# A change to a kernel

A Trainium2 kernel in Tile. Each change is traced through the code before it is run; then its result is given, and at the end why.

## The inputs

From the reference program:

~~~python
D_MODEL = 1024
BATCH = 1
SEQ = 512
DEPTH = 2
N_MIXERS = 2
N_ATTN_LAYERS = (DEPTH + 1) // 2
N_MLSTM_LAYERS = DEPTH // 2
DIL_CONFIGS = ((128, 1), (512, 4), (2048, 16))
N_GROUPS = len(DIL_CONFIGS)
ATTN_HEADS = 8
ATTN_HEAD_DIM = 128
ATTN_WIDTH = ATTN_HEADS * ATTN_HEAD_DIM
ATTN_IN_WIDTH = N_GROUPS * 3 * ATTN_WIDTH
ROT_DIM = ATTN_HEAD_DIM // 4
ROPE_THETA = 500000.0
BLOCK = 128
MLSTM_HEADS = 8
MLSTM_QK_DIM = D_MODEL // 2 // MLSTM_HEADS
MLSTM_V_DIM = D_MODEL // MLSTM_HEADS
QK_WIDTH = MLSTM_HEADS * MLSTM_QK_DIM
MLSTM_IN_WIDTH = 2 * QK_WIDTH + 2 * D_MODEL + 2 * MLSTM_HEADS
MLSTM_CHUNK = 64
CONV_WIDTH = 4
D_FF = -(-8 * D_MODEL // (3 * 256)) * 256
RMS_EPS = 1e-6
kernel_name = 'hybrid_dilated_attn_mlstm'
_drawn_inputs = setup_inputs
def setup_inputs(seed: int = 0) -> dict:
    key = jax.random.key(seed)
    ks = jax.random.split(key, 20)
    def dense(k, shape, fan_in):
        return jax.random.normal(k, shape, jnp.float32) * (fan_in ** -0.5)
    def gain(k, shape):
        return 1.0 + 0.05 * jax.random.normal(k, shape, jnp.float32)
    x = jax.random.normal(ks[0], (BATCH, SEQ, D_MODEL), jnp.float32)
    offset = jax.random.randint(ks[1], (BATCH, 1), 0, 4096, dtype=jnp.int32)
    positions = offset + jnp.arange(SEQ, dtype=jnp.int32)[None, :]
    return {
        'x': x,
        'positions': positions,
        'attn_norm': gain(ks[2], (N_ATTN_LAYERS, D_MODEL)),
        'attn_w_in': dense(ks[3], (N_ATTN_LAYERS, D_MODEL, ATTN_IN_WIDTH), D_MODEL),
        'attn_w_out': dense(ks[4], (N_ATTN_LAYERS, ATTN_WIDTH, D_MODEL), ATTN_WIDTH),
        'mlstm_norm': gain(ks[5], (N_MLSTM_LAYERS, D_MODEL)),
        'mlstm_w_in': dense(ks[6], (N_MLSTM_LAYERS, D_MODEL, MLSTM_IN_WIDTH), D_MODEL),
        'mlstm_conv_w': dense(ks[7], (N_MLSTM_LAYERS, CONV_WIDTH, 2 * QK_WIDTH), CONV_WIDTH),
        'mlstm_conv_b': 0.02 * jax.random.normal(ks[8], (N_MLSTM_LAYERS, 2 * QK_WIDTH), jnp.float32),
        'mlstm_ig_bias': 0.1 * jax.random.normal(ks[9], (N_MLSTM_LAYERS, MLSTM_HEADS), jnp.float32),
        'mlstm_fg_bias': 3.0 + 0.1 * jax.random.normal(ks[10], (N_MLSTM_LAYERS, MLSTM_HEADS), jnp.float32),
        'mlstm_head_gain': gain(ks[11], (N_MLSTM_LAYERS, D_MODEL)),
        'mlstm_w_out': dense(ks[12], (N_MLSTM_LAYERS, D_MODEL, D_MODEL), D_MODEL),
        'ffn_norm': gain(ks[13], (DEPTH, D_MODEL)),
        'ffn_w_in': dense(ks[14], (DEPTH, D_MODEL, 2 * D_FF), D_MODEL),
        'ffn_w_out': dense(ks[15], (DEPTH, D_FF, D_MODEL), D_FF),
        'final_norm': gain(ks[16], (D_MODEL,)),
    }
def setup_inputs(seed=0):
    import zlib
    import numpy as np
    out = dict(_drawn_inputs(seed))
    spreads = {}
    factors = {'attn_norm': 2.711,
     'mlstm_conv_b': 4.767,
     'mlstm_ig_bias': 200.0,
     'mlstm_fg_bias': 32.08,
     'mlstm_head_gain': 5.13}
    for name, (base, spread) in spreads.items():
        noise = np.random.default_rng([zlib.crc32(name.encode()), seed]).standard_normal(out[name].shape)
        drawn = base * np.exp(spread * noise) if base else spread * noise
        out[name] = jnp.asarray(drawn.astype(out[name].dtype))
    for name, factor in factors.items():
        out[name] = (out[name] * factor).astype(out[name].dtype)
    return out
~~~

## The kernel

This version passes the check below. Parts that the changes do not touch are left out, as marked.

~~~python
import itertools
import math
from contextlib import ExitStack
import numpy as np
import concourse.bass as bass
import concourse.tile as tile
from concourse import mybir
from concourse._compat import with_exitstack
F32 = mybir.dt.float32
F32R = mybir.dt.float32r
I32 = mybir.dt.int32
AF = mybir.ActivationFunctionType
ALU = mybir.AluOpType
AX = mybir.AxisListType
P = 128
SEQ = 512
D = 1024
KC = D // P
TB = SEQ // P
HEADS = 8
D_FF = 2816
FC = D_FF // P
EPS = 1e-6
NEG = -1e30
QK_SCALE = 128.0 ** -0.5
TWO_PI = 2.0 * math.pi
ROUND = 1.5 * 2.0 ** 23
# ... lines 28 to 30 left out
PT_BUFS = 4
W_BUFS = 3
SPLITS = [(0, 0), (0, 1), (1, 0)]
K_ID, K_MA, K_M2, K_GA, K_GB, K_MC, K_MB, K_INV, K_SGN, K_END = (
    0, 128, 384, 512, 640, 768, 772, 776, 777, 778)
def shape_constants():
# ... lines 37 to 49 left out
    c[:, K_INV] = np.tile(inv, 8)
    c[:, K_SGN] = np.where(np.arange(P) % 32 < 16, -1.0, 1.0)
    return c
@with_exitstack
def tile_hybrid_dilated_attn_mlstm(
# ... lines 55 to 57 left out
):
# ... lines 59 to 61 left out
    def pool(stack, name, **kw):
        return stack.enter_context(tc.tile_pool(name=name, bufs=1, **kw))
# ... lines 64 to 66 left out
    ps = pool(ctx, "psum", space=bass.MemoryType.PSUM)
    def tap(name, ap):
        if dbg is not None and name in dbg:
            nc.sync.dma_start(dbg[name], ap.bitcast(F32) if ap.dtype == F32R else ap)
    cst = cp.tile([P, K_END], F32, name="cst")
# ... lines 72 to 77 left out
    attn_rows = cp.tile([KC, P], F32, name="attn_rows")
    nc.scalar.dma_start(attn_rows, attn_norm.rearrange("a (r p) -> (a r) p", p=P))
    ones = cp.tile([P, P], F32, name="ones")
    nc.vector.memset(ones, 1.0)
    warm = cp.tile([P, 1], F32, name="warm")
    nc.scalar.activation(warm, ones[:, 0:1], AF.Sin)
    cols = cp.tile([P, 80], F32, name="cols")
    rows = cp.tile([80 - KC, P], F32, name="rows")
    row_of = {"attn": 0}
    def load_rows():
        r0 = KC
        nc.gpsimd.dma_start(cst[:, P:], consts[:, P:])
        for key, src in (
            ("mlstm", mlstm_norm[0:1]), ("ffn", ffn_norm), ("head", mlstm_head_gain[0:1]),
            ("convb", mlstm_conv_b[0:1]), ("convw", mlstm_conv_w[0]),
        ):
            flat = src.rearrange("a (r p) -> (a r) p", p=P)
            n = flat.shape[0]
            row_of[key] = r0
            nc.gpsimd.dma_start(rows[r0 - KC:r0 - KC + n, :], flat)
            r0 += n
    def transpose_rows():
        tp = ps.tile([P, 512], F32, tag="t", name="rowsT", bufs=1)
        nc.tensor.transpose(tp[:, :80 - KC], rows, ident[:80 - KC, :80 - KC])
        nc.vector.tensor_copy(cols[:, KC:], tp[:, :80 - KC])
    def col(key, i):
        return cols[:, row_of[key] + i:row_of[key] + i + 1]
    later = []
    tick = [0]
    order = itertools.count()
    def defer(n, fn):
        later.append((tick[0] + n, next(order), fn))
    def advance():
        tick[0] += 1
        run_deferred(lambda t: t <= tick[0])
    def run_deferred(due=lambda t: True):
        while True:
            ready = sorted((e for e in later if due(e[0])), key=lambda e: e[:2])
            if not ready:
                return
            later.remove(ready[0])
            ready[0][2]()
    def acc_tile(name):
        return ps.tile([P, 512], F32, tag="acc", name=name, bufs=3)
    def rsqrt_newton(tp_pool, v, n, name, y=None):
        if y is None:
            y = tp_pool.tile([P, n], F32, tag="rs_y%d" % n, name=name + "_y", bufs=2)
        a = tp_pool.tile([P, n], F32, tag="rs_a%d" % n, name=name + "_a", bufs=2)
        nc.vector.tensor_single_scalar(a.bitcast(I32), v.bitcast(I32), 1, op=ALU.arith_shift_right)
        nc.vector.tensor_scalar(y.bitcast(I32), a.bitcast(I32), -1, 0x5F3759DF, op0=ALU.mult, op1=ALU.add)
        for _ in range(3):
            nc.vector.scalar_tensor_tensor(a, y, -0.5, y, op0=ALU.mult, op1=ALU.mult)
            nc.vector.tensor_tensor(a, a, v, op=ALU.mult)
            nc.vector.scalar_tensor_tensor(y, a, 1.5, y, op0=ALU.add, op1=ALU.mult)
        return y
    def load_chunk(src, shape, name):
        n = int(np.prod(shape[1:]))
        view = lambda t: t[:, :n].rearrange("p (a b) -> p a b", a=shape[1])
        raw = wp.tile([P, 1024], F32, tag="wraw", name=name + "_w", bufs=W_BUFS)
        if isinstance(src, list):
            w = n // shape[1] // len(src)
            for i, s in enumerate(src):
                nc.sync.dma_start(view(raw)[:, :, i * w:(i + 1) * w], s)
        else:
            nc.sync.dma_start(view(raw), src)
        return raw, n, view, name
    def split_chunk(chunk):
        raw, n, view, name = chunk
        hi = wp.tile([P, 1024], F32R, tag="whi", name=name + "_h", bufs=W_BUFS)
        lo = wp.tile([P, 1024], F32R, tag="wlo", name=name + "_l", bufs=W_BUFS)
        nc.scalar.activation(hi[:, :n], raw[:, :n], AF.Copy)
        nc.vector.tensor_tensor(lo[:, :n], raw[:, :n], hi[:, :n].bitcast(F32), op=ALU.subtract)
        return view(hi), view(lo)
    def split_weights(src, shape, name):
        return split_chunk(load_chunk(src, shape, name))
    def weight_chunk(w2d, ch, c0, n, name):
        rows = slice(ch * 4 * P, (ch * 4 + n) * P)
        if isinstance(w2d, list):
            src = [w[rows, c:c + P].rearrange("(k p) n -> p k n", p=P) for w, c in w2d]
        else:
            src = w2d[rows, c0:c0 + 256].rearrange("(k p) n -> p k n", p=P)
        return load_chunk(src, [P, n, 256], name)
    def split_act(hi, lo, src, gain):
        if gain is None:
            nc.scalar.activation(hi, src, AF.Copy)
            nc.vector.tensor_tensor(lo, src, hi.bitcast(F32), op=ALU.subtract)
        else:
            nc.scalar.activation(hi, src, AF.Copy, scale=gain)
            nc.vector.scalar_tensor_tensor(lo, src, gain, hi.bitcast(F32), op0=ALU.mult, op1=ALU.subtract)
    def x_tiles(name):
        hi = [xp.tile([P, SEQ], F32R, tag="xh%d" % k, name="%s_h%d" % (name, k)) for k in range(KC)]
        lo = [xp.tile([P, SEQ], F32R, tag="xl%d" % k, name="%s_l%d" % (name, k)) for k in range(KC)]
        return hi, lo
    def project(pairs, w2d, c0, nk, evac, name, hook=None, ready=()):
        hi, lo = pairs
        acc = [acc_tile("%s_%d" % (name, m)) for m in range(2)]
        for ch in range((nk + 3) // 4):
            n = min(4, nk - 4 * ch)
            whl = ready[ch] if ready else split_chunk(weight_chunk(w2d, ch, c0, n, "%s_k%d" % (name, ch)))
            for m in range(2):
                for k in range(n):
                    kk = 4 * ch + k
                    for a, b in SPLITS:
                        nc.tensor.matmul(
                            acc[m], whl[a][:, k, m * P:(m + 1) * P], (hi, lo)[b][kk],
                            start=(kk == 0 and (a, b) == SPLITS[0]),
                            stop=(kk == nk - 1 and (a, b) == SPLITS[-1]))
                if 4 * ch + n == nk:
                    if hook is not None and m == 0:
                        hook()
                    evac(m, acc[m])
            advance()
    def project_tokens(pairs, w2d, c0, evac, name, tok=lambda t, tb: t[:, tb * P:(tb + 1) * P]):
        acc = [acc_tile("%s_%d" % (name, m)) for m in range(2)]
        for ch in range(KC // 4):
            whl = split_chunk(weight_chunk(w2d, ch, c0, 4, "%s_k%d" % (name, ch)))
            for m in range(2):
                for i in range(2):
                    for k in range(4):
                        kk = ch * 4 + k
                        for a, b in SPLITS:
                            nc.tensor.matmul(
                                acc[m][:, i * 256:(i + 1) * 256],
                                tok(pairs[a][kk], 2 * m + i), whl[b][:, k, :],
                                start=(kk == 0 and i == 0 and (a, b) == SPLITS[0]),
                                stop=(kk == KC - 1 and (a, b) == SPLITS[-1]),
                                skip_group_check=True)
                if ch == KC // 4 - 1:
                    evac(m, acc[m])
            advance()
    def transpose_into(dst_ps, i, src, n=P):
        nc.tensor.transpose(dst_ps[:, i * n:(i + 1) * n], src, ident)
    def inverse_rms(v, name, box=None):
        r = npl.tile([P, TB], F32, tag="rtok", name=name + "r", bufs=2)
        rbc = npl.tile([P, SEQ], F32, tag="rbc", name=name + "rbc")
        parts = {}
        def finish():
            nc.vector.tensor_scalar(v, v, 1.0 / D, EPS, op0=ALU.mult, op1=ALU.add)
            rsqrt_newton(npl, v, TB, name + "r", r)
            dg = parts["dg"] = npl.tile([P, SEQ], F32, tag="ssum", name=name + "dg")
            for tb in range(TB):
                nc.vector.tensor_scalar(dg[:, tb * P:(tb + 1) * P], ident, r[:, tb:tb + 1], None, op0=ALU.mult)
        def hook():
            bp = ps.tile([P, 512], F32, tag="t", name=name + "bc", bufs=1)
            nc.tensor.matmul(bp, ones, parts["dg"], start=True, stop=True)
            nc.vector.tensor_copy(rbc, bp)
        if box is None:
            finish()
        else:
            box["finish"] = finish
        return rbc, r, hook
    w_in = attn_w_in[0]
    hp = pool(ctx, "h")
    npl = pool(ctx, "norm")
    h = [hp.tile([P, SEQ], F32, name="h%d" % k) for k in range(KC)]
    with ExitStack() as actx:
        ap = pool(actx, "attn")
        first_w = []
        def tok_tile(name):
            return ap.tile([P, 2, SEQ], F32, tag="qk", name=name, bufs=8)
        xt = {}
        for hf in range(2):
# ... lines 240 to 244 left out
            first_w.append(weight_chunk(w_in, hf, 0, 4, "first%d" % hf))
        pair = x_tiles("xa")
        banks = [("s", 2), ("o", 2), ("s", 2), ("o", 2), ("t", 1), ("acc", 3), ("s", 2), ("o", 2)]
        xps = {}
        def x_in(k):
            tag, bufs = banks[k]
            tp = xps[k] = ps.tile([P, 512], F32, tag=tag, name="xT%d" % k, bufs=bufs)
            for tb in range(TB):
                transpose_into(tp, tb, xt[k // 4, tb // 2][:, tb % 2, (k % 4) * P:(k % 4 + 1) * P])
            if k == 0:
                tp0 = ps.tile([P, 512], F32, tag="t", name="arT", bufs=1)
                nc.tensor.transpose(tp0[:, :KC], attn_rows, ident[:KC, :KC])
                nc.vector.tensor_copy(cols[:, :KC], tp0[:, :KC])
            split_act(pair[0][k], pair[1][k], tp, col("attn", k))
        def x_keep(k):
            nc.vector.tensor_copy(h[k], xps[k])
# ... lines 261 to 274 left out
        ss = ap.tile([P, 2, TB], F32, name="x_ss")
        for hf in range(2):
            for tb in range(TB):
                sq = npl.tile([P, SEQ], F32, tag="sq", name="x_sq", bufs=2)
                nc.scalar.activation(sq, xt[hf, tb // 2][:, tb % 2, :], AF.Square, accum_out=ss[:, hf, tb:tb + 1])
        v = npl.tile([P, TB], F32, tag="rs_v4", name="xv", bufs=2)
        nc.vector.tensor_tensor(v, ss[:, 0], ss[:, 1], op=ALU.add)
        rbc, rtok, bc_hook = inverse_rms(v, "x")
        rdil = ap.tile([P, TB], F32, name="rdil")
        def dilated_rstd():
            ex = ap.tile([P, TB, 4], F32, name="rdil_ex")
            nc.vector.tensor_tensor(ex, rtok.unsqueeze(2).to_broadcast([P, TB, 4]),
                                    cst[:, K_MC:K_MC + 4].unsqueeze(1).to_broadcast([P, TB, 4]), op=ALU.mult)
            tp = ps.tile([P, 512], F32, tag="t", name="rdil_ps", bufs=1)
            nc.tensor.matmul(tp[:, :16], cst[:, K_GA:K_GA + P], ex.rearrange("p b c -> p (b c)"),
                             start=True, stop=True)
            ex2 = ap.tile([P, 4, TB], F32, name="rdil_ex2")
            nc.vector.tensor_tensor(ex2, tp[:, :16].rearrange("p (b c) -> p c b", b=TB),
                                    cst[:, K_MB:K_MB + 4].unsqueeze(1).to_broadcast([P, 4, TB]), op=ALU.mult)
            nc.vector.tensor_reduce(rdil, ex2, axis=AX.X, op=ALU.add)
        defer(5, transpose_rows)
        defer(5, dilated_rstd)
        R = 32
        cosn = ap.tile([R, SEQ], F32, name="cosn")
        sinn = ap.tile([R, SEQ], F32, name="sinn")
        cosp = ap.tile([R, SEQ], F32, name="cosp")
        sinp = ap.tile([R, SEQ], F32, name="sinp")
        def permuted(t):
            return t.rearrange("p (j c) -> p c j", c=4)
        def grouped(t):
            return t.rearrange("p (c j) -> p c j", c=4)
        posi = ap.tile([R, SEQ], I32, tag="rt", name="posi", bufs=2)
        nc.gpsimd.dma_start(posi, positions[0:1, :].to_broadcast([R, SEQ]))
        load_rows()
        def rope_tables():
            ang = ap.tile([R, SEQ], F32, tag="p0", name="ang", bufs=2)
            nc.vector.tensor_copy(ang, posi)
            nc.vector.tensor_scalar(ang, ang, cst[:R, K_INV:K_INV + 1], None, op0=ALU.mult)
            n = ap.tile([R, SEQ], F32, tag="p0", name="turns", bufs=2)
# ... lines 314 to 328 left out
        def rotate(t, cos, sin):
            sh = ap.tile([R, 2, SEQ], F32, tag="rt", name="rot", bufs=2)
            nc.vector.stream_shuffle(sh, t[:R], shift)
            cb = cos.unsqueeze(1).to_broadcast([R, 2, SEQ])
            sb = sin.unsqueeze(1).to_broadcast([R, 2, SEQ])
            nc.gpsimd.tensor_tensor(t[:R], t[:R], cb, op=ALU.mult)
            nc.vector.tensor_tensor(sh, sh, sb, op=ALU.mult)
            nc.vector.tensor_tensor(t[:R], t[:R], sh, op=ALU.add)
        o_heads = [ap.tile([P, SEQ], F32, name="oT%d" % k) for k in range(HEADS)]
        def attention_pair(pr):
            nm = "a%d" % pr
            mx = ap.tile([P, 3, 2, 4], F32, tag="mx", name=nm + "mx", bufs=2)
            own = ap.tile([P, 2, 2, 2, 4], F32, tag="own", name=nm + "own", bufs=2)
            oth = ap.tile([P, 2, 2, 2, 4], F32, tag="oth", name=nm + "oth", bufs=2)
            p0, p12, pts, vt = {}, {}, {}, []
            def scores(g, i, q, k):
                if g == 0:
                    p0[i] = ap.tile([P, 7, P], F32, tag="p0", name="%sp0_%d" % (nm, i), bufs=2)
                    for b2 in range(2):
                        sp = ps.tile([P, 512], F32, tag="s", name="%ss0" % nm, bufs=2)
# ... lines 349 to 360 left out
                else:
                    if g == 1:
                        p12[i] = ap.tile([P, 8, P], F32, tag="p12", name="%sp12_%d" % (nm, i), bufs=2)
                    sp = ps.tile([P, 512], F32, tag="s", name="%ss%d" % (nm, g), bufs=2)
# ... lines 365 to 370 left out
            def exponentials():
                nc.vector.tensor_copy(own[:, 0, 0], mx[:, 0])
                nc.vector.tensor_tensor(own[:, 0, 1], mx[:, 1], mx[:, 2], op=ALU.max)
                nb = ap.tile([P, 2, 2, 4], F32, tag="nb", name=nm + "nb", bufs=2)
                nc.vector.tensor_scalar(nb, own[:, 0], -QK_SCALE, None, op0=ALU.mult)
                dn = ap.tile([P, 2, 2, 4], F32, tag="dn", name=nm + "dn", bufs=2)
# ... lines 377 to 388 left out
            def exchange(o):
# ... lines 390 to 392 left out
                ex = ap.tile([P, 2, 2, 4, 4], F32, tag="ex", name=nm + "ex", bufs=2)
# ... lines 394 to 398 left out
                xps = ps.tile([P, 512], F32, tag="t", name=nm + "xps", bufs=1)
                nc.tensor.matmul(xps[:, :64], perm, ex.rearrange("p s i b c -> p (s i b c)"), start=True, stop=True)
                ex2 = ap.tile([P, 4, 4, 4], F32, tag="ex2", name=nm + "ex2", bufs=2)
# ... lines 402 to 406 left out
            def weigh():
                exchange(0)
                exchange(1)
                cf = ap.tile([P, 16], F32, tag="cf", name=nm + "cf", bufs=2)
                ee = ap.tile([P, 2, 16], F32, tag="ee", name=nm + "ee", bufs=2)
# ... lines 412 to 431 left out
            def transposes(i):
                pts[i] = []
                for src, n0, n1 in ((p0[i], 0, 4), (p0[i], 4, 7), (p12[i], 0, 4), (p12[i], 4, 8)):
                    tp = ps.tile([P, 512], F32, tag="s", name=nm + "pT", bufs=2)
                    for j in range(n0, n1):
                        transpose_into(tp, j - n0, src[:, j, :])
                    t = ap.tile([P, 512], F32, tag="pt", name=nm + "pTs", bufs=PT_BUFS)
                    w = (n1 - n0) * P
                    nc.scalar.activation(t[:, :w], tp[:, :w], AF.Copy)
                    pts[i].append(t)
            def values(i):
                pt = pts[i]
                hs = slice(i * P, (i + 1) * P)
                op = ps.tile([P, 512], F32, tag="o", name=nm + "o", bufs=2)
# ... lines 446 to 458 left out
            for g in range(3):
                base = g * 3 * D + pr * 256
                qk = []
                for part in range(2):
                    t = tok_tile("%sg%d_%s" % (nm, g, "qk"[part]))
                    def evac(m, acc, t=t, g=g):
                        if g == 0:
                            nc.vector.tensor_tensor(t[:, m, :], acc, rbc, op=ALU.mult)
                        else:
                            nc.vector.tensor_tensor(grouped(t[:, m, :]), permuted(acc), permuted(rbc), op=ALU.mult)
# ... lines 469 to 475 left out
                if pr == 0 and g == 0:
                    tap("q00", qk[0][:, 0, :])
                for i in range(2):
                    defer(2, lambda g=g, i=i, qk=qk: scores(g, i, *qk))
            defer(2, exponentials)
            late = 0 if pr == HEADS // 2 - 1 else 1
            defer(4 + late, weigh)
            defer(5 + late, lambda: transposes(0))
            defer(6 + late, lambda: values(0))
            defer(6 + late, lambda: transposes(1))
            defer(7 + late, lambda: values(1))
            for g in range(3):
                v = ap.tile([P, TB, 256], F32, tag="v", name="%sv%d" % (nm, g), bufs=4)
                vt.append(v)
                def evac_v(m, acc, v=v, g=g):
                    for i in range(2):
                        tb = 2 * m + i
                        nc.scalar.activation(v[:, tb, :], acc[:, i * 256:(i + 1) * 256], AF.Copy,
                                             scale=(rdil if g else rtok)[:, tb:tb + 1])
                kw = dict(tok=lambda t, c: permuted(t)[:, c, :]) if g else {}
                project_tokens(pair, w_in, g * 3 * D + 2 * D + pr * 256, evac_v, "%sg%dv" % (nm, g), **kw)
        for pr in range(HEADS // 2):
            attention_pair(pr)
        pair = x_tiles("ao")
        for k in range(HEADS - 2):
            split_act(pair[0][k], pair[1][k], o_heads[k], None)
        run_deferred()
        tap("o0", o_heads[0])
        for k in range(HEADS - 2, HEADS):
            split_act(pair[0][k], pair[1][k], o_heads[k], None)
    def add_to_h(c):
        def evac(m, acc):
            nc.vector.tensor_tensor(h[2 * c + m], acc, h[2 * c + m], op=ALU.add)
        return evac
    def out_project(pairs, w2d, nk, name):
        for c in range(KC // 2):
            project(pairs, w2d, c * 256, nk, add_to_h(c), "%s%d" % (name, c))
    out_project(pair, attn_w_out[0], KC, "awo")
    tap("h1", h[0])
    def norm(key, k0, name):
        pair = x_tiles(name)
        ssum = npl.tile([P, SEQ], F32, tag="ssum", name=name + "ssum")
        for k in range(KC):
            split_act(pair[0][k], pair[1][k], h[k], col(key, k0 + k))
            if k == 0:
                nc.scalar.activation(ssum, h[k], AF.Square)
            else:
                sq = npl.tile([P, SEQ], F32, tag="sq", name=name + "sq", bufs=2)
                nc.scalar.activation(sq, h[k], AF.Square)
                nc.vector.tensor_tensor(ssum, ssum, sq, op=ALU.add)
        v = npl.tile([P, TB], F32, tag="rs_v4", name=name + "v", bufs=2)
        box = {}
        def sums():
            sp = ps.tile([P, 512], F32, tag="t", name=name + "ss", bufs=1)
            for tb in range(TB):
                nc.tensor.matmul(sp[:, tb:tb + 1], ssum[:, tb * P:(tb + 1) * P], ones[:, 0:1],
                                 start=True, stop=True)
            nc.vector.tensor_copy(v, sp[:, :TB])
            box["finish"]()
        rbc, r, hook = inverse_rms(v, name, box)
        defer(1, sums)
        return pair, rbc, r, hook
    def ffn_in(layer, fp, pair, rbc, hook):
        wi = ffn_w_in[layer]
        ah = [fp.tile([P, SEQ], F32R, name="f%dah%d" % (layer, j)) for j in range(FC)]
        al = [fp.tile([P, SEQ], F32R, name="f%dal%d" % (layer, j)) for j in range(FC)]
        for j in range(FC):
            nm = "f%dj%d" % (layer, j)
            box = {}
            def evac(m, acc, j=j, nm=nm, box=box):
                t = fp.tile([P, SEQ], F32, tag="gu%d" % m, name=nm + "gu", bufs=2)
                nc.vector.tensor_tensor(t, acc, rbc, op=ALU.mult)
                if m == 0:
                    nc.scalar.activation(t, t, AF.Silu)
                    box["g"] = t
                else:
                    nc.gpsimd.tensor_tensor(t, t, box["g"], op=ALU.mult)
                    split_act(ah[j], al[j], t, None)
            project(pair, [(wi, j * P), (wi, D_FF + j * P)], 0, KC, evac, nm, hook=None if j else hook)
        return ah, al
    pair, rbc, _, hook = norm("ffn", 0, "n1")
    with ExitStack() as fctx:
        fp = pool(fctx, "ffn0")
        a = ffn_in(0, fp, pair, rbc, hook)
        tap("rbc1", rbc)
        out_project(a, ffn_w_out[0], FC, "fo")
    tap("h2", h[0])
    pair, rbc, rtok, hook = norm("mlstm", 0, "n2")
    w_in2 = mlstm_w_in[0]
    with ExitStack() as mctx:
        mp = pool(mctx, "mlstm")
        H = HEADS
        blk = lambda t: t.rearrange("p (b s) -> p b s", b=TB)
        FB = 32 * (TB - 1) + H
        def y_tile(k, name):
            return mp.tile([P, SEQ], F32, tag="my%d" % k, name=name)
        qk = [mp.tile([P, SEQ], F32, name="mqk%d" % k) for k in range(KC)]
        pre = [mp.tile([P, SEQ + 3], F32, name="pre%d" % i) for i in range(2)]
        for t in pre:
            nc.gpsimd.memset(t[:, 0:3], 0.0)
        def project_qk(c, hook=None):
            def evac(m, acc):
                nc.vector.tensor_tensor(pre[m][:, 3:], acc, rbc, op=ALU.mult)
            project(pair, w_in2, c * 256, KC, evac, "mqk%d" % c, hook=hook)
        def convolve(c):
            for m in range(2):
                j = 2 * c + m
                u = mp.tile([P, SEQ], F32, tag="conv", name="conv%d" % j, bufs=2)
                nc.vector.tensor_scalar(u, pre[m][:, 0:SEQ], col("convw", j), None, op0=ALU.mult)
                for w in range(1, 4):
                    nc.vector.scalar_tensor_tensor(u, pre[m][:, w:w + SEQ], col("convw", w * KC + j), u,
                                                   op0=ALU.mult, op1=ALU.add)
                nc.scalar.activation(qk[j], u, AF.Silu, bias=col("convb", j))
        graw = mp.tile([P, KC, 2 * H], F32, name="graw")
        nc.scalar.dma_start(graw, w_in2[:, 3 * D:3 * D + 2 * H].rearrange("(k p) n -> p k n", p=P))
        bias2 = mp.tile([H, 2], F32, name="gbias")
        nc.scalar.dma_start(bias2[:, 0:1], mlstm_ig_bias.rearrange("o h -> h o"))
        nc.scalar.dma_start(bias2[:, 1:2], mlstm_fg_bias.rearrange("o h -> h o"))
        sel = mp.tile([32 + H, H, P], F32R, name="sel")
        nc.gpsimd.memset(sel.bitcast(F32), 0.0)
        for p_ in (0, 32):
            s = slice(p_, p_ + H)
            nc.vector.tensor_copy(sel[s], ident[s, s].unsqueeze(2).to_broadcast([H, H, P]))
        gacc = acc_tile("gates")
        def gates():
            gh = wp.tile([P, KC, P], F32R, tag="whi", name="gates_h", bufs=W_BUFS)
            nc.gpsimd.memset(gh.bitcast(F32), 0.0)
            for o in range(2):
                s = slice(32 * o, 32 * o + H)
                w = graw[:, :, o * H:(o + 1) * H]
                nc.scalar.activation(gh[:, :, s], w, AF.Copy)
                nc.vector.tensor_tensor(gh[:, :, 64 + 32 * o:64 + 32 * o + H], w, gh[:, :, s].bitcast(F32),
                                        op=ALU.subtract)
            for k in range(KC):
                for b_ in range(2):
                    nc.tensor.matmul(gacc, gh[:, k, :], pair[b_][k], start=(k == 0 and b_ == 0),
                                     stop=(k == KC - 1 and b_ == 1))
        defer(1, gates)
        fblk = mp.tile([FB, P], F32, name="fblk")
        eblk = mp.tile([FB, P], F32, name="eblk")
        zblk = mp.tile([FB, P], F32, name="zblk")
        z2blk = mp.tile([FB, P], F32, name="z2blk")
        nc.gpsimd.memset(fblk, 0.0)
        keep, carry, ig, lf, t0, bl, mt = (y_tile(7 - i, "row%d" % i)[:H] for i in range(7))
        nc.gpsimd.memset(keep, 1.0)
        nc.gpsimd.memset(blk(keep)[:, :, 0:1], 0.0)
        nc.gpsimd.memset(carry, 0.0)
        mneg = mp.tile([32 + H, SEQ], F32R, name="mneg")
        nc.gpsimd.memset(mneg.bitcast(F32), 0.0)
        project_qk(0, hook)
        ve = nc.vector
        for t_, p_ in ((lf, 32), (t0, 96)):
            ve.tensor_tensor(t_, gacc[p_:p_ + H, :], rbc[p_:p_ + H, :], op=ALU.mult)
        for b in range(TB):
            ve.scalar_tensor_tensor(fblk[32 * b:32 * b + H], blk(lf)[:, b], bias2[:, 1:2], blk(t0)[:, b],
                                    op0=ALU.add, op1=ALU.add)
        ve.scalar_tensor_tensor(eblk, fblk, -1.0, fblk, op0=ALU.mult, op1=ALU.min)
        nc.scalar.activation(eblk, eblk, AF.Exp)
        for t_, p_ in ((ig, 0), (t0, 64)):
            ve.tensor_tensor(t_, gacc[p_:p_ + H, :], rbc[p_:p_ + H, :], op=ALU.mult)
        ve.scalar_tensor_tensor(ig, ig, bias2[:, 0:1], t0, op0=ALU.add, op1=ALU.add)
        ve.tensor_scalar(zblk, eblk, 2.0, None, op0=ALU.add)
        ve.reciprocal(zblk, zblk)
        ve.tensor_tensor(zblk, zblk, eblk, op=ALU.mult)
        ve.tensor_tensor(z2blk, zblk, zblk, op=ALU.mult)
        ve.tensor_scalar(eblk, z2blk, -2.0 / 17, -2.0 / 15, op0=ALU.mult, op1=ALU.add)
        ve.tensor_tensor(eblk, eblk, z2blk, op=ALU.mult)
        for c in (13, 11, 9, 7, 5, 3):
            ve.scalar_tensor_tensor(eblk, eblk, -2.0 / c, z2blk, op0=ALU.add, op1=ALU.mult)
        ve.scalar_tensor_tensor(eblk, eblk, -2.0, zblk, op0=ALU.add, op1=ALU.mult)
        for b in range(TB):
            s = slice(32 * b, 32 * b + H)
            ve.scalar_tensor_tensor(blk(lf)[:, b], fblk[s], 0.0, eblk[s], op0=ALU.min, op1=ALU.add)
        tap("lf", lf)
        ve.tensor_tensor_scan(bl, keep, lf, 0.0, op0=ALU.mult, op1=ALU.add)
        ve.tensor_tensor(ig, ig, bl, op=ALU.subtract)
        ve.tensor_copy(blk(carry)[:, 1:, 0:1], blk(bl)[:, :TB - 1, P - 1:P])
        ve.tensor_tensor_scan(mt, carry, ig, 0.0, op0=ALU.add, op1=ALU.max)
        ve.tensor_scalar(mneg[:H], mt, -1.0, None, op0=ALU.mult)
        ve.scalar_tensor_tensor(mneg[32:32 + H], mt, -1.0, mneg[:H].bitcast(F32), op0=ALU.mult, op1=ALU.subtract)
        emn = lf
        ve.tensor_tensor(emn, mt, bl, op=ALU.add)
        tap("mm", emn)
        nc.scalar.activation(emn, emn, AF.Exp, scale=-1.0)
        npair = TB * (TB + 1) // 2
        brow = mp.tile([H, npair, P], F32, name="brow")
        bcol = mp.tile([P, npair + TB, H], F32, name="bcol")
        pidx = {}
        i = 0
        for kb in range(TB):
            for qb in range(kb, TB):
                pidx[kb, qb] = i
                if qb == kb:
                    nc.gpsimd.tensor_copy(brow[:, i], ig[:, kb * P:(kb + 1) * P])
                else:
                    nc.gpsimd.tensor_scalar(brow[:, i], brow[:, i - 1], bl[:, qb * P - 1:qb * P], None, op0=ALU.add)
                i += 1
        def exponents():
            tp = ps.tile([P, 512], F32, tag="t", name="bT", bufs=1)
            for i in range(npair):
                nc.tensor.transpose(tp[:, i * H:(i + 1) * H], brow[:, i], ident[:H, :H])
            for b in range(TB):
                i = npair + b
                nc.tensor.transpose(tp[:, i * H:(i + 1) * H], emn[:, b * P:(b + 1) * P], ident[:H, :H])
            nc.vector.tensor_copy(bcol.rearrange("p a b -> p (a b)"), tp[:, :(npair + TB) * H])
        convolve(0)
        for c in range(1, KC // 2):
            project_qk(c)
            convolve(c)
        tap("mq0", qk[0])
        stacks = {}
        def stack(p):
            ql = mp.tile([P, SEQ], F32R, tag="ql", name="ql%d" % p, bufs=2)
            for i in range(2):
                own, oth = slice(i * 64, i * 64 + 64), slice(64 - i * 64, 128 - i * 64)
                q, k = qk[p][own], qk[4 + p][own]
                ks = mp.tile([P, SEQ], F32R, tag="ks%d" % i, name="ks%d_%d" % (p, i), bufs=2)
                qs = mp.tile([P, SEQ], F32R, tag="qs%d" % i, name="qs%d_%d" % (p, i), bufs=2)
                nc.scalar.activation(ks[own], k, AF.Copy)
                nc.vector.tensor_tensor(ks[oth], k, ks[own].bitcast(F32), op=ALU.subtract)
                nc.scalar.activation(qs[own], q, AF.Copy)
                nc.scalar.activation(qs[oth], q, AF.Copy)
                nc.vector.tensor_tensor(ql[own], q, qs[own].bitcast(F32), op=ALU.subtract)
                stacks[2 * p + i] = (ks, qs, ks[own], ql[own])
        vaug = mp.tile([P, TB, H, P + 1], F32, name="vaug")
        for tb in range(TB):
            nc.gpsimd.memset(vaug[:, tb, :, P:P + 1], 1.0)
        y = [None] * H
        sms, nums, yts = {}, {}, {}
        def weights(hh):
            nm = "m%d" % hh
            ks, qs, khi, qlo = stacks[hh]
            nb = ps.tile([P, 512], F32, tag="t", name=nm + "nb", bufs=1)
            nc.tensor.matmul(nb, sel[:, hh, :], mneg, start=True, stop=True)
            tmp = mp.tile([P, TB, P], F32, tag="dtmp", name=nm + "d", bufs=2)
            nc.vector.tensor_tensor(tmp, blk(nb), mask_causal_t.unsqueeze(1).to_broadcast([P, TB, P]), op=ALU.add)
            sm = []
            for kb in range(TB):
                w = SEQ - kb * P
                e = mp.tile([P, w], F32, tag="e%d" % kb, name=nm + "e", bufs=2)
                bias = lambda qb: bcol[:, pidx[kb, qb], hh:hh + 1]
                nc.scalar.activation(e[:, :P], tmp[:, kb, :], AF.Exp, bias=bias(kb))
                for qb in range(kb + 1, TB):
                    o = (qb - kb) * P
                    nc.scalar.activation(e[:, o:o + P], nb[:, qb * P:(qb + 1) * P], AF.Exp, bias=bias(qb))
                sp = ps.tile([P, 512], F32, tag="s", name=nm + "s", bufs=2)
                nc.tensor.matmul(sp[:, :w], ks[:, kb * P:(kb + 1) * P], qs[:, kb * P:], start=True, stop=False)
                nc.tensor.matmul(sp[:, :w], khi[:, kb * P:(kb + 1) * P], qlo[:, kb * P:], start=False, stop=True)
                nc.vector.scalar_tensor_tensor(e, sp[:, :w], 0.125, e, op0=ALU.mult, op1=ALU.mult)
                sm.append(e)
            sms[hh] = sm
        def numerators(hh):
            nm = "m%d" % hh
            sm = sms[hh]
            num = [ps.tile([P, 512], F32, tag="o", name=nm + "num", bufs=2) for _ in range(2)]
            nv = lambda qb: num[qb // 2][:, (qb % 2) * 256:(qb % 2) * 256 + P + 1]
            for qb in range(TB):
                for kb in range(qb + 1):
                    o = (qb - kb) * P
                    nc.tensor.matmul(nv(qb), sm[kb][:, o:o + P], vaug[:, kb, hh, :],
                                     start=(kb == 0), stop=(kb == qb))
            rr = mp.tile([P, TB], F32, tag="rr", name=nm + "rr", bufs=2)
            aa = mp.tile([P, TB], F32, tag="aa", name=nm + "aa", bufs=2)
            s2 = mp.tile([P, TB], F32, tag="s2", name=nm + "s2", bufs=2)
            for t in range(2):
                den = num[t].rearrange("p (a b) -> p a b", a=2)[:, :, P]
                nc.vector.tensor_copy(rr[:, 2 * t:2 * t + 2], den)
            nc.vector.scalar_tensor_tensor(aa, rr, -1.0, rr, op0=ALU.mult, op1=ALU.max)
            nc.vector.tensor_tensor(aa, aa, bcol[:, npair:, hh], op=ALU.max)
            nc.vector.reciprocal(rr, aa)
            for qb in range(TB):
                junk = mp.tile([P, P], F32, tag="junk", name=nm + "j", bufs=2)
                nc.scalar.activation(junk, nv(qb)[:, :P], AF.Square, scale=rr[:, qb:qb + 1],
                                     accum_out=s2[:, qb:qb + 1])
            nc.vector.tensor_scalar(s2, s2, 1.0 / P, EPS, op0=ALU.mult, op1=ALU.add)
            rq = rsqrt_newton(mp, s2, TB, nm + "rq")
            nc.vector.tensor_tensor(rr, rr, rq, op=ALU.mult)
            yt = mp.tile([P, SEQ], F32, tag="yt", name=nm + "yt", bufs=2)
            for qb in range(TB):
                nc.vector.tensor_scalar(yt[:, qb * P:(qb + 1) * P], nv(qb)[:, :P], rr[:, qb:qb + 1], None,
                                        op0=ALU.mult)
            yts[hh] = yt
        def outputs(hh):
            tp = ps.tile([P, 512], F32, tag="t", name="m%dyT" % hh, bufs=1)
            for qb in range(TB):
                transpose_into(tp, qb, yts[hh][:, qb * P:(qb + 1) * P])
            y[hh] = y_tile(hh, "y%d" % hh)
            nc.scalar.activation(y[hh], tp, AF.Copy)
        exponents()
        stack(0)
        for hh, at in enumerate((0, 1, 3, 5, 6, 8, 9, 11)):
            if hh % 2 == 0 and hh:
                defer(at - 2, lambda hh=hh: stack(hh // 2))
            defer(at, lambda hh=hh: weights(hh))
            defer(at + 3, lambda hh=hh: numerators(hh))
            defer(at + 4, lambda hh=hh: outputs(hh))
        for pr in range(H // 2):
            def evac_v(m, acc, pr=pr):
                for i in range(2):
                    tb = 2 * m + i
                    nc.scalar.activation(
                        vaug[:, tb, 2 * pr:2 * pr + 2, 0:P],
                        acc[:, i * 256:(i + 1) * 256].rearrange("p (h d) -> p h d", h=2),
                        AF.Copy, scale=rtok[:, tb:tb + 1])
            project_tokens(pair, w_in2, D + pr * 256, evac_v, "mv%d" % pr)
        ypair = x_tiles("yo")
        hg = mp.tile([P, H], F32, name="halfgain")
        nc.vector.tensor_scalar(hg, cols[:, row_of["head"]:row_of["head"] + H], 0.5, None, op0=ALU.mult)
        for c in range(KC // 2):
            def evac(m, acc, c=c):
                j = 2 * c + m
                t = mp.tile([P, SEQ], F32, tag="conv", name="og%d" % j, bufs=2)
                nc.vector.tensor_tensor(t, acc, rbc, op=ALU.mult)
                nc.scalar.activation(t, t, AF.Tanh, scale=0.5)
                nc.vector.scalar_tensor_tensor(y[j], t, 1.0, y[j], op0=ALU.add, op1=ALU.mult)
            project(pair, w_in2, 2 * D + c * 256, KC, evac, "mo%d" % c)
        run_deferred()
        tap("y0", y[0])
        for j in range(H):
            split_act(ypair[0][j], ypair[1][j], y[j], hg[:, j:j + 1])
    out_project(ypair, mlstm_w_out[0], KC, "mwo")
    tap("h3", h[0])
    pair, rbc, _, hook = norm("ffn", KC, "n3")
    with ExitStack() as fctx:
        fp = pool(fctx, "ffn1")
        gbc = fp.tile([P, D], F32, name="gbc")
        nc.gpsimd.dma_start(gbc, final_norm.unsqueeze(0).to_broadcast([P, D]))
        a = ffn_in(1, fp, pair, rbc, hook)
        ht = [[None, None] for _ in range(TB)]
        for tb in range(TB):
            for n in range(2):
                i = tb * 2 + n
                tp = ps.tile([P, 512], F32, tag="t", name="hT%d" % i, bufs=1)
                for k in range(4):
                    transpose_into(tp, k, h[4 * n + k][:, tb * P:(tb + 1) * P])
                t = xp.tile([P, SEQ], F32, tag="xh%d" % i, name="ht%d" % i)
                nc.scalar.activation(t, tp, AF.Copy)
                ht[tb][n] = t
        wo = ffn_w_out[1]
        NCH = FC // 2
        fss = fp.tile([P, TB, 3], F32, name="fss")
        nc.gpsimd.memset(fss, 0.0)
        tail = 3
        for n in range(2):
            acc = ([acc_tile("fin%d" % i) for i in range(3)] + [ps.tile([P, 512], F32, tag="t", name="fin3", bufs=1)]
                   if n == 0 else
                   [ps.tile([P, 512], F32, tag=tg, name="fin4", bufs=2) for tg in ("s", "s", "o", "o")]
# ... lines 823 to 826 left out
            def mm(whl, ch, i, tb, cs):
                for k in range(2):
                    kk = 2 * ch + k
                    for a_, b_ in SPLITS:
                        nc.tensor.matmul(acc[i][:, cs], a[a_][kk][:, tb * P:(tb + 1) * P], whl[b_][:, k, cs],
                                         start=(kk == 0 and (a_, b_) == SPLITS[0]),
                                         stop=(kk == FC - 1 and (a_, b_) == SPLITS[-1]))
            def load(ch):
                src = wo[ch * 2 * P:(ch + 1) * 2 * P, n * 512:(n + 1) * 512].rearrange("(k p) n -> p k n", p=P)
                return split_weights(src, [P, 2, 512], "fw%d_%d" % (n, ch))
            for ch in range(NCH - tail):
                whl = load(ch)
# ... lines 839 to 841 left out
            for at, tb, cs in tiles:
                for i in range(tail):
                    mm(last[i], NCH - tail + i, at, tb, cs)
                t = ht[tb][n][:, cs]
                nc.vector.tensor_tensor(t, acc[at][:, cs], t, op=ALU.add)
                junk = npl.tile([P, SEQ], F32, tag="sq", name="fsq", bufs=2)
                part = n + (cs.start > 0)
                nc.scalar.activation(junk[:, cs], t, AF.Square, accum_out=fss[:, tb, part:part + 1])
                nc.gpsimd.tensor_tensor(t, t, gbc[:, n * 512 + cs.start:n * 512 + cs.stop], op=ALU.mult)
                if n == 1 and cs.stop == 512:
                    v = npl.tile([P, 1], F32, tag="rs_v1", name="fv%d" % tb, bufs=2)
# ... lines 853 to 855 left out
                    t0, t1 = ht[tb]
                    nc.scalar.activation(t0, t0, AF.Copy, scale=r)
                    nc.scalar.dma_start(out[tb * P:(tb + 1) * P, 0:512], t0)
                    nc.vector.tensor_scalar(t1, t1, r, None, op0=ALU.mult)
                    nc.sync.dma_start(out[tb * P:(tb + 1) * P, 512:1024], t1)
_INS = ['x', 'positions', 'attn_norm', 'attn_w_in', 'attn_w_out', 'mlstm_norm', 'mlstm_w_in',
        'mlstm_conv_w', 'mlstm_conv_b', 'mlstm_ig_bias', 'mlstm_fg_bias', 'mlstm_head_gain',
        'mlstm_w_out', 'ffn_norm', 'ffn_w_in', 'ffn_w_out', 'final_norm']
def kernel(**inputs):
# ... lines 865 to 870 left out
    for name, a in feed:
        arrays[f"in_{name}_dram"] = a
        args.append(nc.dram_tensor(f"in_{name}_dram", a.shape, mybir.dt.from_np(a.dtype), kind="ExternalInput").ap())
    args.append(nc.dram_tensor("out_0_dram", (1, SEQ, D), F32, kind="ExternalOutput").ap())
    with _tile.TileContext(nc) as tc:
        tile_hybrid_dilated_attn_mlstm(tc, *args)
    r = _run(nc, [arrays], core_ids=[0])
    return r.results[0]["out_0_dram"]
~~~

## The check

Each version is built for the chip and then run in the instruction-level simulator with its race detector on. The run must end, and the outputs must be finite and agree with the reference within bounds. A version can fail by a data race, a semaphore race, a deadlock, NaN or inf, wrong values, a read of memory that it has not written, or a refusal by the build. The simulator fills memory that was never written with NaN and refuses most reads of bytes that still belong to an earlier tile. Tile gives a tile its slot at its first write; tiles of one tag take their slots in the order in which the code first writes them, while other ready work may be reordered; a deadlock over slots is found when the kernel is built.

## Change 1, to the kernel above

~~~diff
--- before.py
+++ after.py
@@ -142,6 +142,9 @@
             nc.sync.dma_start(view(raw), src)
         return raw, n, view, name
     def split_chunk(chunk):
+        with tc.high_priority(offset=100):
+            return split_chunk_(chunk)
+    def split_chunk_(chunk):
         raw, n, view, name = chunk
         hi = wp.tile([P, 1024], F32R, tag="whi", name=name + "_h", bufs=W_BUFS)
         lo = wp.tile([P, 1024], F32R, tag="wlo", name=name + "_l", bufs=W_BUFS)
@@ -586,6 +589,18 @@
                     nc.vector.scalar_tensor_tensor(u, pre[m][:, w:w + SEQ], col("convw", w * KC + j), u,
                                                    op0=ALU.mult, op1=ALU.add)
                 nc.scalar.activation(qk[j], u, AF.Silu, bias=col("convb", j))
+        vaug = mp.tile([P, TB, H, P + 1], F32, name="vaug")
+        for tb in range(TB):
+            nc.gpsimd.memset(vaug[:, tb, :, P:P + 1], 1.0)
+        def project_v(pr):
+            def evac(m, acc):
+                for i in range(2):
+                    tb = 2 * m + i
+                    nc.scalar.activation(
+                        vaug[:, tb, 2 * pr:2 * pr + 2, 0:P],
+                        acc[:, i * 256:(i + 1) * 256].rearrange("p (h d) -> p h d", h=2),
+                        AF.Copy, scale=rtok[:, tb:tb + 1])
+            project_tokens(pair, w_in2, D + pr * 256, evac, "mv%d" % pr)
         graw = mp.tile([P, KC, 2 * H], F32, name="graw")
         nc.scalar.dma_start(graw, w_in2[:, 3 * D:3 * D + 2 * H].rearrange("(k p) n -> p k n", p=P))
         bias2 = mp.tile([H, 2], F32, name="gbias")
@@ -610,7 +625,6 @@
                 for b_ in range(2):
                     nc.tensor.matmul(gacc, gh[:, k, :], pair[b_][k], start=(k == 0 and b_ == 0),
                                      stop=(k == KC - 1 and b_ == 1))
-        defer(1, gates)
         fblk = mp.tile([FB, P], F32, name="fblk")
         eblk = mp.tile([FB, P], F32, name="eblk")
         zblk = mp.tile([FB, P], F32, name="zblk")
@@ -622,7 +636,10 @@
         nc.gpsimd.memset(carry, 0.0)
         mneg = mp.tile([32 + H, SEQ], F32R, name="mneg")
         nc.gpsimd.memset(mneg.bitcast(F32), 0.0)
-        project_qk(0, hook)
+        base = tick[0]
+        project_v(0)
+        gates()
+        hook()
         ve = nc.vector
         for t_, p_ in ((lf, 32), (t0, 96)):
             ve.tensor_tensor(t_, gacc[p_:p_ + H, :], rbc[p_:p_ + H, :], op=ALU.mult)
@@ -666,9 +683,9 @@
             for qb in range(kb, TB):
                 pidx[kb, qb] = i
                 if qb == kb:
-                    nc.gpsimd.tensor_copy(brow[:, i], ig[:, kb * P:(kb + 1) * P])
+                    ve.tensor_copy(brow[:, i], ig[:, kb * P:(kb + 1) * P])
                 else:
-                    nc.gpsimd.tensor_scalar(brow[:, i], brow[:, i - 1], bl[:, qb * P - 1:qb * P], None, op0=ALU.add)
+                    ve.tensor_scalar(brow[:, i], brow[:, i - 1], bl[:, qb * P - 1:qb * P], None, op0=ALU.add)
                 i += 1
         def exponents():
             tp = ps.tile([P, 512], F32, tag="t", name="bT", bufs=1)
@@ -678,11 +695,7 @@
                 i = npair + b
                 nc.tensor.transpose(tp[:, i * H:(i + 1) * H], emn[:, b * P:(b + 1) * P], ident[:H, :H])
             nc.vector.tensor_copy(bcol.rearrange("p a b -> p (a b)"), tp[:, :(npair + TB) * H])
-        convolve(0)
-        for c in range(1, KC // 2):
-            project_qk(c)
-            convolve(c)
-        tap("mq0", qk[0])
+        project_v(1)
         stacks = {}
         def stack(p):
             ql = mp.tile([P, SEQ], F32R, tag="ql", name="ql%d" % p, bufs=2)
@@ -697,9 +710,6 @@
                 nc.scalar.activation(qs[oth], q, AF.Copy)
                 nc.vector.tensor_tensor(ql[own], q, qs[own].bitcast(F32), op=ALU.subtract)
                 stacks[2 * p + i] = (ks, qs, ks[own], ql[own])
-        vaug = mp.tile([P, TB, H, P + 1], F32, name="vaug")
-        for tb in range(TB):
-            nc.gpsimd.memset(vaug[:, tb, :, P:P + 1], 1.0)
         y = [None] * H
         sms, nums, yts = {}, {}, {}
         def weights(hh):
@@ -761,23 +771,21 @@
                 transpose_into(tp, qb, yts[hh][:, qb * P:(qb + 1) * P])
             y[hh] = y_tile(hh, "y%d" % hh)
             nc.scalar.activation(y[hh], tp, AF.Copy)
-        exponents()
-        stack(0)
-        for hh, at in enumerate((0, 1, 3, 5, 6, 8, 9, 11)):
-            if hh % 2 == 0 and hh:
-                defer(at - 2, lambda hh=hh: stack(hh // 2))
-            defer(at, lambda hh=hh: weights(hh))
-            defer(at + 3, lambda hh=hh: numerators(hh))
-            defer(at + 4, lambda hh=hh: outputs(hh))
-        for pr in range(H // 2):
-            def evac_v(m, acc, pr=pr):
-                for i in range(2):
-                    tb = 2 * m + i
-                    nc.scalar.activation(
-                        vaug[:, tb, 2 * pr:2 * pr + 2, 0:P],
-                        acc[:, i * 256:(i + 1) * 256].rearrange("p (h d) -> p h d", h=2),
-                        AF.Copy, scale=rtok[:, tb:tb + 1])
-            project_tokens(pair, w_in2, D + pr * 256, evac_v, "mv%d" % pr)
+        def at_tick(t, fn):
+            defer(base + t - tick[0], fn)
+        at_tick(8, exponents)
+        for p, t in enumerate((8, 11, 14, 17)):
+            at_tick(t, lambda p=p: stack(p))
+        for hh, t in enumerate((9, 10, 12, 13, 15, 16, 18, 19)):
+            at_tick(t, lambda hh=hh: weights(hh))
+            at_tick(t + 3, lambda hh=hh: numerators(hh))
+            at_tick(t + 4, lambda hh=hh: outputs(hh))
+        for c in (0, 2, 1, 3):
+            project_qk(c)
+            convolve(c)
+        tap("mq0", qk[0])
+        project_v(2)
+        project_v(3)
         ypair = x_tiles("yo")
         hg = mp.tile([P, H], F32, name="halfgain")
         nc.vector.tensor_scalar(hg, cols[:, row_of["head"]:row_of["head"] + H], 0.5, None, op0=ALU.mult)
~~~

### Trace

1. Inventory, in diff order.
 - `split_chunk` becomes a wrapper that opens `tc.high_priority(offset=100)` around the old body. It touches tags `whi`, `wlo`, `wraw`.
 - `vaug`, its ones column and a new `project_v(pr)` move before the gates. It uses `acc` banks and reads `rtok`.
 - `defer(1, gates)` is removed.
 - `project_qk(0, hook)` becomes `base = tick[0]`, `project_v(0)`, `gates()`, `hook()`.
 - The `brow` copies and adds move from gpsimd to vector.
 - The loop of `convolve` and `project_qk` leaves its place before `stack`; `project_v(1)` takes it.
 - The deferred schedule becomes `at_tick` with fixed numbers for `exponents`, `stack`, `weights`, `numerators`, `outputs`. The qk projections follow in the order 0, 2, 1, 3, then `project_v(2)` and `project_v(3)`.

2. Wrapper of `split_chunk`. Can a hoisted split take a slot still in use? `whi` has 3 slots, and the code order near the gates is mv0_k0, mv0_k1, gates_h, mv1_k0. First writes of one tag keep code order, so mv1_k0 takes the slot of mv0_k0 after its matmuls. `return view(hi), view(lo)` still reaches the callers through the wrapper. Priority changes which ready instruction goes first, not the dependencies.

3. `project_v(0)` and `rtok`. The evacuation reads `scale=rtok[:, tb:tb + 1]`. Who writes it? `norm` ran `defer(1, sums)` at tick `base`. `project_tokens` has `for ch in range(KC // 4)`, so 2 chunks. After chunk 0, `advance()` makes the tick base+1 and runs `sums`, whose `box["finish"]()` calls `rsqrt_newton(npl, v, TB, name + "r", r)`. The evacuation comes in chunk 1, so `rtok` is written by then. The tick ends at base+2.

4. `gates()` and `hook()`. `gacc` is an `acc` tile with 3 slots. The two accumulators of mv0 are written first and `gacc` third, as its first write is in `gates()`. The hook reads `parts["dg"]`, set in `finish` during step 3, and writes `rbc`. The vector lines reading `gacc` and `rbc` follow both. `gates_h` is zeroed in full by memset before the 16 matmuls. `project_qk(c)` without a hook uses the completed `rbc`. Nothing is missing here.

5. `brow` on vector. `brow[:, i]` is `[8, 128]`, starting at partition 0, and `bl[:, qb * P - 1:qb * P]` is a per-partition scalar at partition 0. All operands are fp32 in SBUF, and no two inputs start in different quadrants, the case the Trainium skill's VectorE page warns of. For i = 0 the copy reads `ig`; for i = 1 the add reads `brow[:, 0]` just written. Tile tracks these reads after writes.

6. Ticks. After `project_v(1)` the tick is base+4. `at_tick(t, fn)` calls `defer(base + t - tick[0], fn)`, and `defer` stores `tick[0] + n`, thus base+t exactly. Entries: exponents 8; stacks 8, 11, 14, 17; weights 9, 10, 12, 13, 15, 16, 18, 19. In `run_deferred` entries with `t <= tick[0]` run at once, inside `advance()`.

7. The projection loop `for c in (0, 2, 1, 3)`. `project` with nk = 8 has `(8 + 3) // 4` = 2 chunks, each ending in `advance()`.
 - c = 0: ticks base+5, base+6. Then `convolve(0)` writes `qk[0]` and `qk[1]`.
 - c = 2: chunk 0 ends at base+7. Chunk 1 evacuates into `pre[0]`, `pre[1]`, then `advance()` makes base+8. Only after `project_qk(2)` returns does `convolve(2)` run, with j = 4 and 5.

8. What does base+8 run? `exponents` first (lower order number), then `stack(0)`. `exponents` reads `brow` and `emn`, both written. `stack(0)` executes `q, k = qk[p][own], qk[4 + p][own]` with p = 0, so `qk[0]` and `qk[4]`. Then `nc.scalar.activation(ks[own], k, AF.Copy)` reads `qk[4]`.

9. Is `qk[4]` written by then? The only line that writes any `qk[j]` in this section is `nc.scalar.activation(qk[j], u, AF.Silu, ...)` in `convolve`, and j = 4 occurs only for c = 2. That call stands after the `project_qk(2)` whose last `advance()` runs `stack(0)`. No `advance()` count can shift this: `gates`, `hook` and `convolve` advance nothing, and `base` is taken before all of them. So the program reads `qk[4]` before it writes it, in program order. Each `mqk` tile has its own name, hence its own tag, so no earlier write under that name exists. Tile has no producer to order the read after; at most it makes the later `convolve(2)` write wait for the read.

10. The other stacks. `stack(1)` at 11 needs `qk[1]` and `qk[5]`, written by `convolve(0)` and `convolve(2)` before tick 9. c = 1 ends at base+10, c = 3 at base+12, so `qk[2]`, `qk[6]` for `stack(2)` at 14 and `qk[3]`, `qk[7]` for `stack(3)` at 17 are there. Only the first stack is early, by one call.

11. Later consumers. `numerators(0)` at 12 reads heads from `project_v(0)`; `numerators(4)` at 18 and `numerators(6)` at 21 follow `project_v(2)` (done at 14) and `project_v(3)` (done at 16). The gate loop `mo` runs ticks 17 to 24: mo0 reads y[0], y[1] while the tick is 17, their outputs at 13 and 14; mo3 reads y[6], y[7] while the tick is 23, their outputs at 22 and 23. Stacks rotate 2 slots: `stack(2)` at 14 follows `weights(0)` and `weights(1)` at 9 and 10. Rows in tags my1 to my7 are last read in `exponents` at 8 or earlier, before the first `outputs` at 13. These close.

12. Weighing. The one fault is certain on every schedule: `stack(0)` is emitted one call ahead of the `convolve(2)` that first writes `qk[4]`. The activation into `ks[own]` meets a tile nobody has written. The forecast is a read of unwritten memory; NaN spreading from it, or a build stop over a tile without a slot, are weaker alternatives for how the same fault shows itself.

Verdict before the run: it reads memory that it has not written, or goes out of bounds (chance of passing: 3 in 100).

### Result

The version read memory that it had not written, or went out of bounds.

~~~text
RuntimeError: Attempt to read data for sbuf tensor mqk4_6990 (id: 832) accessed memory that's potentially conflicting with
  - f0ah4_4585 (line 543, id: 511)
~~~

## Trying a fix

Step 9 found this fault: mqk4_6990 is `qk[4]`, read by `stack(0)` before `convolve(2)` writes it; f0ah4_4585 is the earlier ffn0 tile whose bytes it meets. The repair must place `stack(0)` after `convolve(2)` and before `weights(0)`; tick 9 does both.

~~~diff
--- before.py
+++ after.py
@@ -775,5 +775,5 @@
             defer(base + t - tick[0], fn)
         at_tick(8, exponents)
-        for p, t in enumerate((8, 11, 14, 17)):
+        for p, t in enumerate((9, 11, 14, 17)):
             at_tick(t, lambda p=p: stack(p))
         for hh, t in enumerate((9, 10, 12, 13, 15, 16, 18, 19)):
~~~

Tick base+9 comes in the first chunk of c = 1, after `convolve(2)`. `weights(0)` is also due at 9, but the stacks are deferred first, so `stack(0)` has the lower order number and runs before it. The other stacks keep their ticks, and the two slots per tag suffice. The remaining risk is a later fault which the stopped run never reached, such as one in the reordered heads; the recounted ticks show none. Chance of passing: 90 in 100.

The patched version passed the check.

The run confirms that the one-tick move passes with the rest of change 1 kept; the patched version was not run on a chip. It cures the fault: `stack(0)` now comes after `convolve(2)` in the code. It gives up one tick of lead of `stack(0)` over `weights(0)`. The other stacks already follow their `convolve` calls, so no other place needs mending. The wrapper of `split_chunk` and the `brow` moves passed only together with the rest.

## Why change 1 failed

The rule that decides is program order in the code: Tile can order a read only after a write that the code has already issued. The simulator's refusal of an earlier tile's bytes made the slip visible. In the first kernel all four `convolve` calls stood before `stack(0)`. A chip would be harmed too (not run): the keys of heads 0 and 1 would come from leftover bytes.

The trace in hindsight. Step 9 decides the case and holds, resting on the tick count of steps 6 to 8. Step 10 also holds on recount: `qk[1]` and `qk[5]` precede tick 11, and base+10 and base+12 close c = 1 and c = 3 before 14 and 17. The pass of the patched version, which moves the first stack alone, agrees with it. Step 9's remark that Tile "at most" makes the later write wait is not tested by either run. The first result settles step 12's alternatives: the read was refused, and the message names neither NaN nor a build stop.

To carry over. When deferred work is rescheduled by fixed ticks, count which `advance()` call runs each entry and check that the code has written every tile it reads before the entry itself runs. An entry that runs earlier in the same `advance()` call counts as before, as `stack(0)` does for `weights(0)` in the patch; a writer placed after the function that advances comes too late.
